# A change to a kernel

A Trainium2 kernel in Tile for eight cores. Each change is traced through the code before it is run; then its result is given, and at the end why.

## The inputs

From the reference program:

~~~python
D_MODEL = 1024
BATCH = 1
SEQ = 256
DEPTH = 2
ROPE_THETA = 500000.0
NORM_EPS = 1e-6
LN_EPS = 1e-5
Q_BLOCK = 128
N_EVEN = (DEPTH + 1) // 2
N_ODD = DEPTH // 2
A_WIDTH = D_MODEL // 2
A_QK_DIM = 64
A_HEADS = A_WIDTH // (2 * A_QK_DIM)
A_V_DIM = 2 * A_QK_DIM
A_ROT = A_QK_DIM // 4
B_WIDTH = D_MODEL // 2
B_GROUPS = 4
B_GROUP_CH = B_WIDTH // B_GROUPS
B_CHUNK = 128
EVEN_IN = 3 * A_WIDTH + 2 * B_WIDTH
C_WIDTH = D_MODEL // 2
C_WINDOWS = (2, 4, 8, 16)
C_GROUPS = len(C_WINDOWS)
C_GROUP_CH = C_WIDTH // C_GROUPS
D_HEADS = 8
D_NOPE = 64
D_ROPE = 32
D_V = 64
D_Q_RANK = 384
D_KV_RANK = 256
D_WIDTH = D_HEADS * D_V
ODD_IN = C_WIDTH + D_Q_RANK + D_KV_RANK + D_ROPE
FFN_DENSE = 2816
N_EXPERTS = 8
TOP_K = 2
FFN_EXPERT = 3584
kernel_name = "hybrid_diffattn_sgu_pool_mla_moe"
~~~

## The kernel

This version passes the check below. Parts that the changes do not touch are left out, as marked.

~~~python
import math
import ml_dtypes
import numpy as np
import concourse.bass as bass
import concourse.tile as tile
from concourse import mybir
BF = mybir.dt.bfloat16
FH = mybir.dt.float16
F32 = mybir.dt.float32
I32 = mybir.dt.int32
U32 = mybir.dt.uint32
OP = mybir.AluOpType
AF = mybir.ActivationFunctionType
AX = mybir.AxisListType
GROUPS = [list(range(8))]
ALL8 = ("core_a", "core_b", "hbm")
QUAD = ("core_a", "core_b")
NEG = -1.0e9
def input_shard_spec():
    return {
        "norm_ffn_even": (None, ALL8),
        "norm_mix_odd": (None, ALL8),
# ... lines 23 to 40 left out
def _rope(rot):
    pos = np.arange(256, dtype=np.float32)
    inv = (np.float32(500000.0) ** (-np.arange(0, rot, 2, dtype=np.float32) / np.float32(rot))).astype(np.float32)
    ang = (pos[:, None] * inv[None, :]).astype(np.float32)
    return np.cos(ang).astype(np.float32), np.sin(ang).astype(np.float32)
def _constants():
    i = np.arange(128)
    cf = {}
    cosd, sind = _rope(32)
    cosd, sind = cosd.reshape(2, 128, 16), sind.reshape(2, 128, 16)
    cf["rope"] = np.concatenate([np.concatenate([cosd[c], cosd[c], -sind[c], sind[c]], 1) for c in range(2)], 1)
    cf["p4"] = np.broadcast_to((4.0 * (i % 16))[:, None], (128, 2))
    cf["bsum"] = ((i[:, None] // 4) == (i[None, :] // 4)).astype(np.float32)
    cosa, sina = _rope(16)
    pb, pf = [], []
    for r in range(8):
        g, c = r // 2, r % 2
        w = (2, 4, 8, 16)[g]
        t = np.arange(256)[:, None]
        s = (c * 128 + i)[None, :]
        cnt = np.minimum(s + 1, w)
        band = np.where((t <= s) & (t > s - w), 1.0 / cnt, 0.0) - (t == s)
        band = band.reshape(2, 128, 128).transpose(1, 0, 2).reshape(128, 256)
        kind = np.zeros((128, 2), np.float32)
        if 1 <= r < 5:
            kind[0:96, 0] = 1.0
        elif r >= 5:
            kind[0:96 if r < 7 else 64, 1] = 1.0
        pb.append(np.concatenate([band.astype(np.float16).view(ml_dtypes.bfloat16),
                                  kind.astype(ml_dtypes.bfloat16)], axis=1))
        own4 = np.where(i // 16 == r, 4.0 * (i % 16), -4096.0).astype(np.float32)
        own, oth = slice(c * 128, c * 128 + 128), slice(128 - c * 128, 256 - c * 128)
        pf.append(np.concatenate([x for q in (own, oth) for x in (cosa[q], cosa[q], -sina[q], sina[q])] + [np.full((128, 4), r, np.float32), np.repeat(own4[:, None], 2, axis=1), np.full((128, 2), 0.0 if c else NEG, np.float32)], axis=1))
    return cf, np.concatenate(pb, 0), np.concatenate(pf, 0)
class Ordered:
    def __init__(self, tc, eng):
        self._tc, self._eng = tc, eng
    def __getattr__(self, name):
        f = getattr(self._eng, name)
        def call(*a, **k):
            r = f(*a, **k)
            if hasattr(r, "ins"):
                self._tc.keep_in_program_order(r)
            return r
        return call
class Exchange:
    def __init__(self, tc, outs):
        self._cm = tc.collective(replica_groups=GROUPS, shared_outs=outs, sems=len(outs))
        self._cc = self._cm.__enter__()
        self._next = 0
    def send(self, out, in_, **pattern):
        sem = self._cc.sems[self._next]
        self._next += 1
        return sem, self._cc.remote_dma_broadcast_einops(out, in_, remote_sem=sem, **pattern), out
    def wait(self, sent):
        sem, inc, out = sent
        self._cc.wait_inc(sem, inc, acquire=[out])
    def swap(self, out, in_, **pattern):
        self.wait(self.send(out, in_, **pattern))
    def close(self):
        self._cm.__exit__(None, None, None)
def kernel(tc, ins, outs):
    nc = tc.nc
    cf, pb, pf = _constants()
    def pack(parts, dt):
        offs, o = {}, 0
        for k, v in parts.items():
            offs[k] = (o, o + v.shape[1])
            o += v.shape[1]
        return offs, np.ascontiguousarray(np.concatenate([v.astype(dt) for v in parts.values()], axis=1))
# ... lines 111 to 114 left out
    pid = nc.partition_id()
    c_ = pid % 2
    g_ = pid // 2
    V, S, T = Ordered(tc, nc.vector), Ordered(tc, nc.scalar), Ordered(tc, nc.tensor)
    G = Ordered(tc, nc.gpsimd)
    def load(out, in_, eng=None):
        return (eng or nc.sync).dma_start(out=out, in_=in_)
    def stream(out, in_, after=None):
        d = nc.sync.dma_start(out=out, in_=in_)
        if after is not None:
            tc.add_manual_dep(
                d.ins, after.ins.name,
                mybir.DependencyInfo(mybir.DependencyClass.Sync, mybir.DependencyReason.DATA),
                reason="keep the exchange ahead of the loads",
            )
        return d
    with tc.tile_pool(name="const", bufs=1) as kp, tc.tile_pool(name="ring", bufs=7) as wp:
        def kt(shape, dt, name):
            return kp.tile(shape, dt, name=name)
        diff = kt([128, 128], F32, "diff")
# ... lines 135 to 137 left out
        fw = kt([128, 512], BF, "fw")
# ... lines 139 to 142 left out
        CF = kt([128, cf_np.shape[1]], F32, "CF")
        PF = kt([128, pf.shape[1]], F32, "PF")
        ident = kt([128, 128], BF, "ident")
        identh = kt([128, 128], FH, "identh")
# ... lines 147 to 149 left out
        V.tensor_scalar(out=ident[:], in0=diff[:], scalar1=0.0, scalar2=None, op0=OP.is_equal)
        V.tensor_scalar(out=identh[:], in0=diff[:], scalar1=0.0, scalar2=None, op0=OP.is_equal)
        V.tensor_scalar(out=lt_[:], in0=diff[:], scalar1=0.0, scalar2=None, op0=OP.is_gt)
        V.tensor_scalar(out=le_[:], in0=diff[:], scalar1=0.0, scalar2=None, op0=OP.is_ge)
        V.tensor_scalar(out=tri[:], in0=diff[:], scalar1=0.0, scalar2=NEG, op0=OP.is_gt, op1=OP.mult)
        consts = {"ident": ident, "identh": identh, "lt": lt_, "le": le_, "tri": tri, "iota1": iota1}
        kb = lambda n: consts[n][:]
        kf = lambda n: CF[:, cf_off[n][0]:cf_off[n][1]]
        h1T = [kt([128, 128], F32, f"h1T{c}") for c in range(2)]
        h2T = [kt([128, 128], F32, f"h2T{c}") for c in range(2)]
        with_nc = nc.allow_non_contiguous_dma(reason="small vectors")
        with_nc.__enter__()
        vecf = kt([128, 20], F32, "vecf")
        rw = kt([128, 8], BF, "rw")
        rwf = kt([128, 8], F32, "rwf")
        fg = kt([128, 256], BF, "fg")
        mhalf = kt([128, 8], F32, "mhalf")
        V.memset(mhalf[:], -0.5)
        eps = kt([128, 1], F32, "eps")
        V.memset(eps[:], 1e-6)
        def fill(dst, n):
            for _ in range(n):
                T.matmul(dst, lhsT=fw[:, 0:128], rhs=fw[:], start=True, stop=True, skip_group_check=True)
        def rpow(out, in_, n):
            G.tensor_tensor(out=out, in0=in_, in1=mhalf[:, 0:n], op=OP.pow)
        NCH = 7
        wgc, wuc, wdq = [None] * NCH, [None] * NCH, [None] * 4
        def slot(pool, name):
            return pool.tile([128, 8192], BF, name=name, tag="slot")
        pieces = []
        def kbytes(ap):
            return 2 * int(np.prod(ap.shape)) / 1000.0 * (1.83 if ap.shape[-1] < 256 else 1.0)
        def gu_alloc(ch):
            t = slot(wp, f"gu{ch}")
            wgc[ch] = t[:, 0:4096].rearrange("p (k f) -> p k f", k=8)
            wuc[ch] = t[:, 4096:8192].rearrange("p (k f) -> p k f", k=8)
            fs = slice(ch * 512, ch * 512 + 512)
            for dst, src in ((wgc[ch], ins["moe_wg"]), (wuc[ch], ins["moe_wu"])):
                v = src[0, 0, :, fs].rearrange("(k p) f -> p k f", p=128)
                for h in range(4):
                    pieces.append((dst[:, 2 * h:2 * h + 2, :], v[:, 2 * h:2 * h + 2, :]))
        def dn_alloc(pool, b):
            t = slot(pool, f"dn{b}")
            wdq[b] = t[:, 0:7168].rearrange("p (k d) -> p k d", k=28)
            v = ins["moe_wd"][0, 0, :, b * 256:b * 256 + 256].rearrange("(k p) d -> p k d", p=128)
            cuts = (0, 7, 14, 21, 24, 27, 28) if b == 3 else (0, 7, 14, 21, 28)
            for lo, hi in zip(cuts, cuts[1:]):
                pieces.append((wdq[b][:, lo:hi, :], v[:, lo:hi, :]))
        def window(kb_, after):
            while pieces and (kb_ is None or kb_ >= 0.5 * kbytes(pieces[0][0])):
                if kb_ is not None:
                    kb_ -= kbytes(pieces[0][0])
                stream(*pieces.pop(0), after=after)
        with tc.tile_pool(name="early", bufs=1) as ep, \
                tc.tile_pool(name="ps", bufs=7, space=bass.MemoryType.PSUM) as pp, \
                tc.tile_pool(name="psf", bufs=1, space=bass.MemoryType.PSUM) as fp:
            def et(shape, dt, name, tag=None, bufs=None):
                kw = {"tag": tag, "bufs": bufs} if tag else {}
                return ep.tile(shape, dt, name=name, **kw)
            def bank(dt=F32):
                return pp.tile([128, 512 if dt == F32 else 1024], dt, name="ps")
# ... lines 211 to 215 left out
            GP = G
# ... lines 217 to 224 left out
            for j in (4, 0, 1, 3, 2):
                src = we[:, bass.ds(g_ * 128 + 512 * j, 128)]
                load(win[:, :, j * 128:j * 128 + 128], src.rearrange("(k p) f -> p k f", p=128),
                     nc.scalar if j in (4, 1, 2) else nc.sync)
            load(rows[0:1, :], ins["norm_ffn_even"][0:1, :], GP)
            load(rows[1:2, :], ins["norm_mix_odd"][0:1, :], GP)
            load(rows[2:3, :], ins["pool_scale"][0:1, :], GP)
            load(rows[3:4, :], ins["sgu_b"][0, 0:1, :], GP)
            load(rows[4:12, :], ins["norm_ffn_odd"][0, :].rearrange("(k p) -> k p", p=128), GP)
            PB = et([128, 258], BF, "PB")
            lm = et([128, 4, 64], BF, "lm")
            bc = et([128, 3, 128], BF, "bc")
            sw = et([128, 128], BF, "sw")
            load(sw[:], ins["sgu_w"][0, 0, :, :])
            load(bc[:, 0, :], ins["sgu_ln_g"][0:1, :].partition_broadcast(128).rearrange("q a f -> q (a f)"))
            load(bc[:, 1, :], ins["sgu_ln_b"][0:1, :].partition_broadcast(128).rearrange("q a f -> q (a f)"))
            xsl = et([128, 2, 128], BF, "xsl")
            load(xsl[:], ins["x"][0, :, bass.ds(pid * 128, 128)].rearrange("(c p) f -> p c f", p=128))
            wo = et([128, 8, 128], BF, "wo")
            load(wo[:], ins["w_out_even"][0].rearrange("(k p) f -> p k f", p=128))
            for j, n in enumerate(("lam_q1", "lam_k1", "lam_q2", "lam_k2")):
                load(lm[:, j, :], ins[n][0:1, :].partition_broadcast(128).rearrange("q a f -> q (a f)"))
            load(bc[:, 2, :], ins["subln_g"][0:1, :].partition_broadcast(128).rearrange("q a f -> q (a f)"))
            ffw = slot(wp, "ffw")
            wgu = [ffw[:, i * 2816:i * 2816 + 2816].rearrange("p (k f) -> p k f", k=8) for i in range(2)]
            load(wgu[0], ins["ffn_wg"][0].rearrange("(k p) f -> p k f", p=128))
            load(wgu[1], ins["ffn_wu"][0].rearrange("(k p) f -> p k f", p=128))
            load(wd[:, 0:2, :], ins["ffn_wd"][0, 0:256, :].rearrange("(k p) f -> p k f", p=128))
            wio = ins["w_in_odd"][0]
            wx = et([128, 8, 128], BF, "wx")
            wl = et([128, 8, 96], BF, "wl")
            wuq = et([96, 4, 96], BF, "wuq")
            wkv = et([96, 3, 128], BF, "wkv")
            wuqg = et([96, 4, 96], FH, "wuqg")
            wkvg = et([96, 3, 128], FH, "wkvg")
            pw = et([128, 128], BF, "pw")
            woc = et([128, 4, 128], BF, "woc")
            wod = et([128, 8, 128], BF, "wod")
            wo_ = ins["w_out_odd"][0]
            load(wl[:], wio[:, bass.ds((pid * 7 // 8) * 96 + 512, 96)].rearrange("(k p) f -> p k f", p=128))
            late = [
                (wx[:], wio[:, bass.ds(g_ * 128, 128)].rearrange("(k p) f -> p k f", p=128)),
                (PB[:], d_pb[bass.ds(pid * 128, 128), :]),
                (CF[:], d_cf[:, :]),
                (wuq[:], ins["w_uq"][0].rearrange("(k p) f -> p k f", p=96)),
                (wkv[:, 0:2], ins["w_ukv"][0, 0:192].rearrange("(k p) f -> p k f", p=96)),
                (wkv[0:64, 2], ins["w_ukv"][0, 192:256, :]),
                (pw[:], ins["pool_w"][0, 0, :, :]),
                (rw[:], ins["router"][0]),
                (woc[:], wo_[0:512, :].rearrange("(k p) f -> p k f", p=128)),
                (wod[0:64], wo_[512:1024, :].rearrange("(k p) f -> p k f", p=64)),
                (wod[64:128], wo_[512:1024, :].rearrange("(k p) f -> p k f", p=64)),
                (fg[:], ins["final_norm"].rearrange("(b f) -> b f", b=4).unsqueeze(0).to_broadcast([32, 4, 256])),
            ]
            pieces.extend(late)
            for ch in range(6):
                gu_alloc(ch)
            ident, identh = kb("ident"), kb("identh")
            ones1 = ones[:, 0:1]
            fb = fp.tile([128, 512], F32, name="fb")
            gmf = et([128, 8], F32, "gmf")
            gff = vecf[:, 4:12]
            mask_a = et([128, 128], BF, "mask_a")
            band = PB[:, 0:256].bitcast(FH).rearrange("p (j s) -> p j s", j=2)
# ... lines 289 to 299 left out
            def xpose(h, xx):
                ps = bank(BF)
                for k in range(8):
                    T.transpose(ps[:, k * 128:k * 128 + 128], xx[:, k * 128:k * 128 + 128], ident)
                V.tensor_tensor(out=xT[:, h], in0=ps[:].rearrange("p (k t) -> p k t", k=8),
                                in1=gmf[:].unsqueeze(2).to_broadcast([128, 8, 128]), op=OP.mult)
            def rstd(h, xx):
                S.activation(out=junk[:], in_=xx[:], func=AF.Square, accum_out=st[:, h:h + 1])
                V.tensor_scalar(out=st[:, 2 + h:3 + h], in0=st[:, h:h + 1], scalar1=1.0 / 1024, scalar2=1e-6, op0=OP.mult, op1=OP.add)
                rpow(rst[:, h:h + 1], st[:, 2 + h:3 + h], 1)
            def proj(dst, h, j):
                for k in range(8):
                    T.matmul(dst, lhsT=xT[:, h, k], rhs=win[:, k, j * 128:j * 128 + 128], start=k == 0, stop=k == 7)
            fill(fb[:], 4)
            pgm = bank(BF)
            T.transpose(pgm[:, 0:8], gm[:], ident[0:8, 0:8])
            V.tensor_copy(gmf[:], pgm[:, 0:8])
            xpose(0, x_own)
            xpose(1, x_oth)
            fill(fb[:], 4)
            rstd(0, x_own)
            V.tensor_scalar(out=mask_a[:], in0=ones[:], scalar1=PF[:, 70:71], scalar2=None, op0=OP.mult)
            rstd(1, x_oth)
            V.tensor_scalar(out=rst[:, 2:3], in0=rst[:, 0:1], scalar1=0.125, scalar2=None, op0=OP.mult)
            load(rows[12:16, 0:96], ins["q_norm_g"][0, :].rearrange("(k p) -> k p", p=96), GP)
            load(rows[16:18, 0:96], ins["kv_norm_g"][0, 0:192].rearrange("(k p) -> k p", p=96), GP)
            load(rows[18:19, 0:64], ins["kv_norm_g"][0:1, 192:256], GP)
            load(rows[19:20, :], ins["norm_ffn_odd"][0:1, bass.ds(pid * 128, 128)], GP)
            proj(p_vb[:, 0:128], 0, 4)
            gv = et([128, 128], F32, "gv")
            gu = et([128, 128], F32, "gu")
            lns = et([128, 2], F32, "lns")
            S.activation(out=gv[:], in_=p_vb[:, 0:128], func=AF.Gelu_apprx_tanh, scale=rst[:, 0:1], accum_out=lns[:, 0:1])
            S.activation(out=junk[:, 0:128], in_=gv[:], func=AF.Square, accum_out=lns[:, 1:2])
            x1.swap(lnr[:].bitcast(U32), lns[:].bitcast(U32), repeat="R p f -> S p R f")
            def rope(dst, src, scal, C, Sn, n, half, name):
                t1 = et([128, n, 2 * half], F32, "rt" + name)
                t2 = et([128, n, 2 * half], F32, "ru" + name)
                bcst = lambda ap: ap.unsqueeze(1).to_broadcast([128, n, ap.shape[-1]])
                V.scalar_tensor_tensor(out=t1[:], in0=src, scalar=scal, in1=bcst(C), op0=OP.mult, op1=OP.mult)
                V.scalar_tensor_tensor(out=t2[:, :, 0:half], in0=src[:, :, half:], scalar=scal, in1=bcst(Sn[:, 0:half]), op0=OP.mult, op1=OP.mult)
                V.scalar_tensor_tensor(out=t2[:, :, half:], in0=src[:, :, 0:half], scalar=scal, in1=bcst(Sn[:, half:]), op0=OP.mult, op1=OP.mult)
                V.tensor_tensor(out=dst, in0=t1[:], in1=t2[:], op=OP.add)
# ... lines 343 to 346 left out
            def head_in(j, src, h, sc_):
                sv_ = src.rearrange("p (b d) -> p b d", d=64)
                S.activation(out=qkb[:, j, :, 16:64], in_=sv_[:, :, 16:64], func=AF.Copy, scale=rst[:, sc_:sc_ + 1])
                rope(qkb[:, j, :, 0:16], sv_[:, :, 0:16], rst[:, sc_:sc_ + 1], PF[:, 32 * h:32 * h + 16], PF[:, 32 * h + 16:32 * h + 32], 2, 8, f"a{j}")
# ... lines 351 to 390 left out
            vn = et([128, 128], FH, "vn")
            V.scalar_tensor_tensor(out=vn[:], in0=gv[:], scalar=lv[:, 1:2], in1=bc[:, 1, :], op0=OP.mult, op1=OP.add)
            lp = et([128, 2, 64], F32, "lp")
            lss = et([128, 4], F32, "lss")
            nlam = et([128, 1], F32, "nlam")
            wsT = et([128, 128], BF, "wsT")
            proj(p_v[:, 0:128], 0, 2)
            proj(p_v[:, 128:256], 1, 2)
            T.transpose(pw_[:, 0:128], sw[:], ident)
            S.activation(out=vv[:, 0, :], in_=p_v[:, 0:128], func=AF.Copy, scale=rst[:, 0:1])
            S.activation(out=vv[:, 1, :], in_=p_v[:, 128:256], func=AF.Copy, scale=rst[:, 1:2])
            T.transpose(pw_[:, 128:148], rows[:], ident[0:20, 0:20])
            ptx = [pt2[:, 0:256], p_q[:].bitcast(FH)[:, 0:256]]
            for i in range(2):
                for j in range(2):
                    T.transpose(ptx[i][:, j * 128:j * 128 + 128], ex[:, i, j * 128:j * 128 + 128], identh)
            V.reciprocal(rl[:], ls[:])
            for i in range(2):
                V.tensor_copy(pT[:, i], ptx[i])
            V.tensor_copy(vecf[:], pw_[:, 128:148])
            V.tensor_tensor(out=lp[:], in0=lm[:].rearrange("p (a b) d -> p a b d", b=2)[:, :, 0, :],
                            in1=lm[:].rearrange("p (a b) d -> p a b d", b=2)[:, :, 1, :], op=OP.mult)
            V.tensor_reduce(out=lss[:, 0:2], in_=lp[:], axis=AX.X, op=OP.add)
            V.tensor_tensor(out=wsT[:], in0=pw_[:, 0:128], in1=kb("le"), op=OP.mult)
            S.activation(out=lss[:, 2:4], in_=lss[:, 0:2], func=AF.Exp)
            for i in range(2):
                for j in range(2):
# ... lines 418 to 421 left out
            V.tensor_tensor(out=nlam[:], in0=lss[:, 3:4], in1=lss[:, 2:3], op=OP.subtract)
            V.scalar_tensor_tensor(out=rl[:, 1:2], in0=nlam[:], scalar=-0.2, in1=rl[:, 1:2], op0=OP.add, op1=OP.mult)
            oa = et([128, 128], F32, "oa")
            V.tensor_scalar(out=oa[:], in0=po[:, 0:128], scalar1=rl[:, 0:1], scalar2=None, op0=OP.mult)
            V.scalar_tensor_tensor(out=oa[:], in0=po[:, 128:256], scalar=rl[:, 1:2], in1=oa[:], op0=OP.mult, op1=OP.add)
            oss = et([128, 2], F32, "oss")
            S.activation(out=junk[:, 128:256], in_=oa[:], func=AF.Square, accum_out=oss[:, 0:1])
            cat = et([128, 2, 128], FH, "cat")
            V.scalar_tensor_tensor(out=cat[:, 1, :], in0=pm[:, 0:128], scalar=vecf[:, 3:4], in1=gu[:], op0=OP.add, op1=OP.mult)
            V.tensor_scalar(out=oss[:, 1:2], in0=oss[:, 0:1], scalar1=1.0 / 81.92, scalar2=1e-6 / 0.64, op0=OP.mult, op1=OP.add)
            ors = et([128, 1], F32, "ors")
            rpow(ors[:], oss[:, 1:2], 1)
            V.tensor_tensor(out=oa[:], in0=oa[:], in1=bc[:, 2, :], op=OP.mult)
            pc = bank(FH)
            catT = et([128, 2, 128], FH, "catT")
            T.transpose(pc[:, 128:256], cat[:, 1, :], identh)
            S.copy(out=catT[:, 1], in_=pc[:, 128:256])
            fill(fb[:], 2)
            V.tensor_scalar(out=cat[:, 0, :], in0=oa[:], scalar1=ors[:, 0:1], scalar2=None, op0=OP.mult)
            T.transpose(pc[:, 0:128], cat[:, 0, :], identh)
            i_cat = V.tensor_copy(catT[:, 0], pc[:, 0:128])
            window(950, i_cat)
            x1.swap(catR[:], catT[:], repeat="R p a f -> S p R a f")
            ph = [bank(), bank()]
            for c in range(2):
                T.matmul(ph[c][:, 0:128], lhsT=xsl[:, c, :], rhs=ident, start=True, stop=False, skip_group_check=True)
            fill(fb[:], 8)
            for c in range(2):
                for j in range(8):
                    kind, g = j // 4, j % 4
                    T.matmul(ph[c][:, 0:128], lhsT=wo[:, j, :], rhs=catR[:, 2 * g + c, kind, :], start=False, stop=j == 7, skip_group_check=True)
            def send_slice(src, hT, gain, name, npiece, nfill, xch, rcv):
                snd = et([128, 260], FH, "snd" + name)
                sq = [et([128, 128], BF, f"sq{name}{c}") for c in range(2)]
                pq = bank()
                for c in range(2):
                    S.activation(out=sq[c][:], in_=src[c], func=AF.Square)
                    V.tensor_scalar(out=snd[:, c * 128:c * 128 + 128], in0=src[c], scalar1=gain, scalar2=None, op0=OP.mult)
                    T.matmul(pq[:, c:c + 1], lhsT=sq[c][:], rhs=ones1, start=True, stop=True)
                window(npiece, V.tensor_copy(snd[:, 256:260].bitcast(F32), pq[:, 0:2]))
                if hT is not None:
                    for c in range(2):
                        S.copy(out=hT[c][:], in_=src[c])
                fill(fb[:], nfill)
                xch.swap(rcv.bitcast(U32), snd[:].bitcast(U32), repeat="R p f -> S p R f")
                ss = et([128, 4], F32, "ss" + name)
                V.tensor_reduce(out=ss[:, 0:2], in_=rcv.bitcast(F32)[:, :, 128:130].rearrange("p r c -> p c r"),
                                axis=AX.X, op=OP.add)
                V.tensor_scalar(out=ss[:, 0:2], in0=ss[:, 0:2], scalar1=1.0 / 1024, scalar2=1e-6, op0=OP.mult, op1=OP.add)
                rpow(ss[:, 2:4], ss[:, 0:2], 2)
                return rcv, ss[:, 2:4], ss[:, 0:2]
# ... lines 473 to 487 left out
            def gu_mm(c, i):
                for k in range(8):
                    T.matmul(pgu[2 * c + i][:, 0:352], lhsT=r1[:, k, c * 128:c * 128 + 128], rhs=wgu[i][:, k, :], start=k == 0, stop=k == 7)
            def gu_act(c):
                sg = et([128, 352], F32, f"sg{c}")
                S.activation(out=sg[:], in_=pgu[2 * c][:, 0:352], func=AF.Silu, scale=rs1[:, c:c + 1])
                V.scalar_tensor_tensor(out=hm[c][:, 0:352], in0=pgu[2 * c + 1][:, 0:352], scalar=rs1[:, c:c + 1], in1=sg[:], op0=OP.mult, op1=OP.mult)
            def hid_t(c):
                for f in range(3):
                    T.transpose(pt3[:, c * 384 + f * 128:c * 384 + f * 128 + 128], hm[c][:, f * 128:f * 128 + 128], identh)
                V.tensor_copy(hT[:, :, c * 128:c * 128 + 128], pt3[:, c * 384:c * 384 + 384].rearrange("p (f t) -> p f t", f=3))
# ... lines 499 to 508 left out
            def dn_mm(c, dd):
                for e in range(2):
                    d = 2 * dd + e
                    for f in range(3):
                        n = 128 if f < 2 else 96
                        T.matmul(pye(dd, e)[:, c * 128:c * 128 + 128], lhsT=wd[0:n, f, d * 128:d * 128 + 128],
                                 rhs=hT[0:n, f, c * 128:c * 128 + 128], start=f == 0, stop=f == 2)
# ... lines 516 to 611 left out
            k2 = et([128, 2, 2, 32], F32, "k2")
            rtab = kf("rope").rearrange("p (c t h) -> p c t h", c=2, t=2)
            def rope2(eng, a):
                eng.tensor_tensor(out=k1[:, a], in0=rr_[:, a], in1=rtab[:, :, 0, :], op=OP.mult)
                eng.tensor_tensor(out=k2[:, a, :, 0:16], in0=rr_[:, a, :, 16:32], in1=rtab[:, :, 1, 0:16], op=OP.mult)
                eng.tensor_tensor(out=k2[:, a, :, 16:32], in0=rr_[:, a, :, 0:16], in1=rtab[:, :, 1, 16:32], op=OP.mult)
                eng.tensor_tensor(out=qb[:, a, :, 64:96], in0=k1[:, a], in1=k2[:, a], op=OP.add)
            for c in range(2):
                S.activation(out=rr_[:, 1, c, :], in_=pkp[:, c * 32:c * 32 + 32], func=AF.Copy, scale=rs2[:, c:c + 1])
            rope2(V, 1)
            S.copy(out=pl[:], in_=ppl[:, 0:128])
            poc = ppl
            T.matmul(poc[:, 128:256], lhsT=pw[:], rhs=pl[:], start=True, stop=True)
            for c in range(2):
                S.activation(out=rr_[:, 0, c, :], in_=pqk[:, c * 96 + 64:c * 96 + 96], func=AF.Copy, scale=sv[:, c:c + 1])
            for c in range(2):
                S.activation(out=qb[:, 0, c, 0:64], in_=pqk[:, c * 96:c * 96 + 64], func=AF.Copy, scale=sv[:, c:c + 1])
            for c in range(2):
                V.tensor_scalar(out=qb[:, 1, c, 0:64], in0=pkv[:, c * 128:c * 128 + 64], scalar1=sv[:, 2 + c:3 + c], scalar2=None, op0=OP.mult)
# ... lines 631 to 634 left out
            for a in range(2):
                for c in range(2):
                    T.transpose(pt4[a][0:96, c * 128:c * 128 + 128], qb[:, a, c, :], identh)
            S.copy(out=qT[:, 0:256], in_=pt4[0][0:96, 0:256])
            V.tensor_copy(qT[:, 256:512], pt4[1][0:96, 0:256])
            fill(fb[:], 1)
            T.matmul(ps2[:, 0:128], lhsT=qT[:, 0:128], rhs=qT[:, 256:384], start=False, stop=False, skip_group_check=True)
            T.matmul(ps2[:, 128:384], lhsT=qT[:, 128:256], rhs=qT[:, 256:512], start=False, stop=True, skip_group_check=True)
            fill(fb[:], 6)
            nm2 = et([128, 2], F32, "nm2")
# ... lines 645 to 647 left out
            pr2 = et([128, 384], FH, "pr2")
            pT2 = et([128, 384], FH, "pT2")
            spans = ((0, 128), (128, 384))
            for c, (lo, hi) in enumerate(spans):
                V.tensor_reduce(out=nm2[:, c:c + 1], in_=ps2[:, lo:hi], axis=AX.X, op=OP.max, negate=True)
                S.activation(out=ex2[:, lo:hi], in_=ps2[:, lo:hi], func=AF.Exp, bias=nm2[:, c:c + 1], scale=1.0, accum_out=ls2[:, c:c + 1])
            S.activation(out=mx[:, 0:128], in_=poc[:, 128:256], func=AF.Copy, scale=vecf[:, 2:3])
            for c in range(2):
                S.activation(out=vd[:, c, :], in_=pkv[:, c * 128 + 64:c * 128 + 128], func=AF.Copy, scale=sv[:, 2 + c:3 + c])
            pt5 = [pt4[0], bank(FH)]
            for c, (lo, hi) in enumerate(spans):
                V.reciprocal(rl2[:, c:c + 1], ls2[:, c:c + 1])
                V.tensor_scalar(out=pr2[:, lo:hi], in0=ex2[:, lo:hi], scalar1=rl2[:, c:c + 1], scalar2=None, op0=OP.mult)
                for j in range(lo // 128, hi // 128):
                    T.transpose(pt5[c][:, j * 128:j * 128 + 128], pr2[:, j * 128:j * 128 + 128], identh)
            S.copy(out=pT2[:, 0:128], in_=pt5[0][:, 0:128])
            V.tensor_copy(pT2[:, 128:384], pt5[1][:, 128:384])
            po0, po1 = bank(), bank()
            fill(fb[:], 2)
            T.matmul(po0[0:64, 0:128], lhsT=vd[:, 0, :], rhs=pT2[:, 0:128], start=True, stop=True)
            S.copy(out=mx[0:64, 128:256], in_=po0[0:64, 0:128])
            T.matmul(po1[64:128, 0:128], lhsT=vd[:, 0, :], rhs=pT2[:, 128:256], start=True, stop=False)
            T.matmul(po1[64:128, 0:128], lhsT=vd[:, 1, :], rhs=pT2[:, 256:384], start=False, stop=True)
            i_mx = V.tensor_copy(mx[64:128, 128:256], po1[64:128, 0:128])
            window(1440, i_mx)
            fill(fb[:], 10)
            x3.swap(mr[:], mx[:], repeat="R p f -> S p R f")
            p3c = [bank(), bank()]
            h3T = [et([128, 128], F32, f"h3T{c}") for c in range(2)]
            h3b = [et([128, 128], FH, f"h3b{c}") for c in range(2)]
            sq3 = [et([128, 128], BF, f"sq3{c}") for c in range(2)]
            snd3 = et([128, 256], FH, "snd3")
            lg = et([128, 18], F32, "lg")
            pl3 = bank()
            pt6 = bank(FH)
            for c in range(2):
                for g in range(4):
                    T.matmul(p3c[c][:, 0:128], lhsT=woc[:, g, :], rhs=mr[:, 2 * g + c, 0:128], start=g == 0, stop=False)
            for h in range(8):
                for c in range(2):
                    T.matmul(p3c[c][:, 0:128], lhsT=wod[64 * c:64 * c + 64, h, :], rhs=mr[64 * c:64 * c + 64, h, 128:256],
                             start=False, stop=h == 7)
            for c in range(2):
                V.tensor_tensor(out=h3T[c][:], in0=p3c[c][:, 0:128], in1=h2T[c][:], op=OP.add)
                S.activation(out=sq3[c][:], in_=h3T[c][:], func=AF.Square)
            for c in range(2):
                S.copy(out=h3b[c][:], in_=h3T[c][:])
            fill(fb[:], 2)
            for c in range(2):
                T.matmul(pl3[:, c * 9:c * 9 + 8], lhsT=h3T[c][:], rhs=rwf[:], start=True, stop=True)
                T.matmul(pl3[:, c * 9 + 8:c * 9 + 9], lhsT=sq3[c][:], rhs=ones1, start=True, stop=True)
            V.tensor_copy(lg[:], pl3[:, 0:18])
            for c in range(2):
                T.transpose(pt6[:, c * 128:c * 128 + 128], h3b[c][:], identh)
            i_s3 = V.tensor_copy(snd3[:], pt6[:, 0:256])
            window(None, i_s3)
# ... lines 704 to 740 left out
            P = [kt([128, 256], FH, f"P{c}") for c in range(2)]
# ... lines 742 to 746 left out
        with tc.tile_pool(name="late", bufs=1) as lp_, \
                tc.tile_pool(name="acc", bufs=1, space=bass.MemoryType.PSUM) as ap, \
                tc.tile_pool(name="ps2", bufs=4, space=bass.MemoryType.PSUM) as pp, \
                tc.tile_pool(name="ring2", bufs=2) as wp2:
            def lt(shape, dt, name, **kw):
                return lp_.tile(shape, dt, name=name, **kw)
            def bank(dt=F32):
                return pp.tile([128, 512 if dt == F32 else 1024], dt, name="pq")
# ... lines 755 to 762 left out
            yacc = [ap.tile([128, 512], F32, name=f"ya{d}") for d in range(4)]
# ... lines 764 to 767 left out
            for k in range(8):
                if k % 2:
                    V.tensor_scalar(out=xg[:, k, :], in0=pg8[k][:, 0:256], scalar1=gff[:, k:k + 1], scalar2=None, op0=OP.mult)
                else:
                    S.activation(out=xg[:, k, :], in_=pg8[k][:, 0:256], func=AF.Copy, scale=gff[:, k:k + 1])
            S.activation(out=th[:], in_=dz[:], func=AF.Tanh, scale=0.5)
            S.activation(out=warm[:], in_=th[:], func=AF.Silu)
            ne = nc.tensor.value_load(cnt[0:1, 0:1], min_val=1, max_val=256)
            nh = nc.tensor.value_load(cnt[0:1, 1:2], min_val=0, max_val=255) + 1
            sr, sh = nc.tensor.shape_register(0), nc.tensor.shape_register(1)
            nc.tensor.move_shape([sr], [[(1, ne)]])
            nc.tensor.move_shape([sh], [[(1, nh)]])
            hb = lt([128, 28, 256], BF, "hb")
            dyn = lambda ap: ap.shape_from_register(sr)
            dynh = lambda ap: ap.shape_from_register(sh)
            PT = lt([128, 2, 2, 128], FH, "PT")
            for f in range(28):
                ch, fo = f // 4, f % 4
                ps = pq4[f % 4]
                for w_, o in ((wgc[ch], 0), (wuc[ch], 256)):
                    for k in range(8):
                        st_ = f < 4 and k == 0
                        oo, ii = ps[:, o:o + 256], xg[:, k, :]
                        T.matmul(oo if st_ else dyn(oo), lhsT=w_[:, k, fo * 128:fo * 128 + 128], rhs=ii if st_ else dyn(ii),
                                 start=k == 0, stop=k == 7, skip_group_check=True)
                sg = lt([128, 256], F32, "sg", bufs=3)
                S.activation(out=sg[:], in_=ps[:, 0:256], func=AF.Silu)
                V.tensor_tensor(out=hb[:, f, :], in0=sg[:], in1=ps[:, 256:512], op=OP.mult)
                if 9 <= f < 17:
                    b, c = (f - 9) // 2, (f - 9) % 2
                    for q, pos4 in ((0, kf("p4")[:, 0:1]), (1, PF[:, 68:69])):
                        V.tensor_scalar(out=fold[:, q, b, c, :], in0=io1[:, 0:128], scalar1=-float(64 * c + b + 1),
                                        scalar2=pos4, op0=OP.add, op1=OP.is_equal)
                if f == 5:
                    ga = kt([128, 2], F32, "ga")
                    gate = kt([128, 2], F32, "gate")
                    V.tensor_tensor(out=ga[:], in0=s12[:, :, 0], in1=s12[:, :, 1], op=OP.subtract)
                    V.tensor_tensor(out=ga[:], in0=ga[:], in1=th[:], op=OP.mult)
                    V.tensor_tensor(out=ga[:], in0=ga[:], in1=sel[:], op=OP.add)
                    V.tensor_scalar(out=gate[:], in0=ga[:], scalar1=0.5, scalar2=None, op0=OP.mult)
                    for c in range(2):
                        V.tensor_scalar(out=Pg[:, c, :], in0=io1, scalar1=pos[:, c:c + 1], scalar2=gate[:, c:c + 1], op0=OP.is_equal, op1=OP.mult)
                if f == 8:
                    ptp = pq4[3][:].bitcast(FH)
                    for s in range(2):
                        for c in range(2):
                            j = 2 * s + c
                            T.transpose(ptp[:, j * 128:j * 128 + 128], Pg[:, c, s * 128:s * 128 + 128], kb("identh"))
                    V.tensor_copy(PT[:].rearrange("p s c t -> p (s c t)"), ptp[:, 0:512])
            S.activation(out=warm[:], in_=rs3[:], func=AF.Sqrt)
            part_a = lt([128, 2, 768], BF, "part_a")
            part_b = lt([128, 2, 256], BF, "part_b")
            rr_a = lt([128, 2, 768], BF, "rr_a")
            rr_b = lt([128, 2, 256], BF, "rr_b")
            def scatter(b, ys, dst):
                for c in range(2):
                    T.matmul(pq4[2 + c][:, 0:256], lhsT=PT[:, 0, c, :], rhs=ys[:, 0, :], start=True, stop=False, skip_group_check=True)
                    T.matmul(dynh(pq4[2 + c][:, 0:256]), lhsT=PT[:, 1, c, :], rhs=dynh(ys[:, 1, :]), start=False, stop=True, skip_group_check=True)
                S.copy(out=dst[:, 0, :], in_=pq4[2][:, 0:256])
                V.tensor_copy(dst[:, 1, :], pq4[3][:, 0:256])
# ... lines 828 to 841 left out
            def rows_out(b, src):
                ysb[b] = lt([128, 2, 256], BF, "ys", bufs=2)
                S.copy(out=ysb[b][:, 0, :], in_=src[0])
                V.tensor_copy(ysb[b][:, 1, :], src[1])
            def to_rows(b, yT):
                pys = [pq4[s][:].bitcast(BF) for s in range(2)]
                for s in range(2):
                    for e in range(2):
                        T.transpose(pys[s][:, e * 128:e * 128 + 128], yT[:, e, s * 128:s * 128 + 128], kb("ident"))
                rows_out(b, [p[:, 0:256] for p in pys])
            def down_tm(lo, hi, first, last):
                for f in range(lo, hi):
                    T.matmul(yacc[0][:, 0:256], lhsT=hb[:, f, 0:128], rhs=wdq[3][:, f, :], start=f == first, stop=f == last, skip_group_check=True)
                    oo, ii = yacc[1][:, 0:256], wdq[3][:, f, :]
                    T.matmul(oo if f == first else dynh(oo), lhsT=hb[:, f, 128:256], rhs=ii if f == first else dynh(ii),
                             start=f == first, stop=f == last, skip_group_check=True)
# ... lines 858 to 881 left out
            for b in range(4):
                for c in range(2):
                    T.matmul(pz[:, 0:256], lhsT=fold[:, 0, b, c, :], rhs=rr_b[:, c, :] if b == 3 else rr_a[:, c, b * 256:b * 256 + 256],
                             start=False, stop=b == 3 and c == 1, skip_group_check=True)
                if b == 2:
                    fill(yacc[0][:], 2)
            jz = lt([128, 256], F32, "jz")
            zg = lt([128, 256], F32, "zg")
            sz = lt([128, 2], F32, "sz")
            rz = lt([128, 1], F32, "rz")
            oz = lt([128, 256], BF, "oz")
            S.activation(out=jz[:], in_=pz[:, 0:256], func=AF.Square, accum_out=sz[:, 0:1])
            pzs = yacc[3]
            T.matmul(pzs[:, 0:1], lhsT=kf("bsum"), rhs=sz[:, 0:1], start=True, stop=True)
            V.tensor_tensor(out=zg[:], in0=pz[:, 0:256], in1=fg[:], op=OP.mult)
            S.activation(out=sz[:, 1:2], in_=pzs[:, 0:1], func=AF.Sqrt, scale=1.0 / 1024, bias=eps[:, 0:1])
            V.reciprocal(rz[:], sz[:, 1:2])
            V.tensor_scalar(out=oz[:, 0:144], in0=zg[:, 0:144], scalar1=rz[:, 0:1], scalar2=None, op0=OP.mult)
            S.activation(out=oz[:, 144:256], in_=zg[:, 144:256], func=AF.Copy, scale=rz[:, 0:1])
            ov = outs[0][0].rearrange("(c r p) (b f) -> c (p b) r f", c=2, r=8, b=4)
            so = [x4.send(og[h, :, :], oz[h, :], repeat="R p f -> S p R f") for h in halves]
            for each in so:
                x4.wait(each)
            x4.close()
            for c, h in enumerate(halves):
                load(ov[c], og[h, :, :], nc.sync if c else nc.scalar)
~~~

## The check

Each version is built for the chip and then run in the instruction-level simulator with its race detector on. The run must end, and the outputs must be finite and agree with the reference within bounds. A version can fail by a data race, a semaphore race, a deadlock, NaN or inf, wrong values, a read of memory that it has not written, or a refusal by the build. The simulator fills memory that was never written with NaN and refuses most reads of bytes that still belong to an earlier tile. Tile gives a tile its slot at its first write; tiles of one tag take their slots in the order in which the code first writes them, while other ready work may be reordered; a deadlock over slots is found when the kernel is built. The race detector takes semaphore waits and drains, with what follows from them, as order. Queue order serves between TensorE's matmuls and transposes, except in the row-tile case below; on another engine it does not order a compute instruction's write after an earlier compute instruction's read, whatever the distance. It also counts as data races, when nothing orders them, two engines on one PSUM bank and 32-partition quadrant, reads included; two matmuls from different row tiles of one tiling mode into one bank and quadrant; and two Pool instructions in which different Q7 cores both read or both write the same 16 partitions, the cores being counted from each operand's start partition. A wait on an engine's compute instruction covers its earlier compute instructions. Most reads of SBUF or PSUM bytes last written under another tensor's name are refused, padding included.

## Change 1, to the kernel above

~~~diff
--- before.py
+++ after.py
@@ -49,8 +49,6 @@
     cosd, sind = _rope(32)
     cosd, sind = cosd.reshape(2, 128, 16), sind.reshape(2, 128, 16)
     cf["rope"] = np.concatenate([np.concatenate([cosd[c], cosd[c], -sind[c], sind[c]], 1) for c in range(2)], 1)
-    cf["p4"] = np.broadcast_to((4.0 * (i % 16))[:, None], (128, 2))
-    cf["bsum"] = ((i[:, None] // 4) == (i[None, :] // 4)).astype(np.float32)
     cosa, sina = _rope(16)
     pb, pf = [], []
     for r in range(8):
@@ -70,7 +68,8 @@
                                   kind.astype(ml_dtypes.bfloat16)], axis=1))
         own4 = np.where(i // 16 == r, 4.0 * (i % 16), -4096.0).astype(np.float32)
         own, oth = slice(c * 128, c * 128 + 128), slice(128 - c * 128, 256 - c * 128)
-        pf.append(np.concatenate([x for q in (own, oth) for x in (cosa[q], cosa[q], -sina[q], sina[q])] + [np.full((128, 4), r, np.float32), np.repeat(own4[:, None], 2, axis=1), np.full((128, 2), 0.0 if c else NEG, np.float32)], axis=1))
+        pf.append(np.concatenate([x for q in (own, oth) for x in (cosa[q], cosa[q], -sina[q], sina[q])] + [np.full((128, 4), r, np.float32), np.repeat(own4[:, None], 2, axis=1), np.full((128, 2), 0.0 if c else NEG, np.float32),
+                                                                                            np.repeat((4.0 * (i % 16)).astype(np.float32)[:, None], 2, axis=1), np.repeat((i % 4 - 1.5).astype(np.float32)[:, None], 2, axis=1)], axis=1))
     return cf, np.concatenate(pb, 0), np.concatenate(pf, 0)
 class Ordered:
     def __init__(self, tc, eng):
@@ -239,9 +238,9 @@
             load(bc[:, 0, :], ins["sgu_ln_g"][0:1, :].partition_broadcast(128).rearrange("q a f -> q (a f)"))
             load(bc[:, 1, :], ins["sgu_ln_b"][0:1, :].partition_broadcast(128).rearrange("q a f -> q (a f)"))
             xsl = et([128, 2, 128], BF, "xsl")
-            load(xsl[:], ins["x"][0, :, bass.ds(pid * 128, 128)].rearrange("(c p) f -> p c f", p=128))
-            wo = et([128, 8, 128], BF, "wo")
-            load(wo[:], ins["w_out_even"][0].rearrange("(k p) f -> p k f", p=128))
+            wo = et([128, 4, 256], BF, "wo")
+            for a in range(2):
+                load(wo[64 * a:64 * a + 64], ins["w_out_even"][0, 512 * a:512 * a + 512, :].rearrange("(g f e) n -> f g (e n)", g=4, e=2))
             for j, n in enumerate(("lam_q1", "lam_k1", "lam_q2", "lam_k2")):
                 load(lm[:, j, :], ins[n][0:1, :].partition_broadcast(128).rearrange("q a f -> q (a f)"))
             load(bc[:, 2, :], ins["subln_g"][0:1, :].partition_broadcast(128).rearrange("q a f -> q (a f)"))
@@ -258,8 +257,8 @@
             wuqg = et([96, 4, 96], FH, "wuqg")
             wkvg = et([96, 3, 128], FH, "wkvg")
             pw = et([128, 128], BF, "pw")
-            woc = et([128, 4, 128], BF, "woc")
-            wod = et([128, 8, 128], BF, "wod")
+            wod = et([128, 1024], BF, "wod")
+            vps = et([64, 2], F32, "vps")
             wo_ = ins["w_out_odd"][0]
             load(wl[:], wio[:, bass.ds((pid * 7 // 8) * 96 + 512, 96)].rearrange("(k p) f -> p k f", p=128))
             late = [
@@ -271,9 +270,8 @@
                 (wkv[0:64, 2], ins["w_ukv"][0, 192:256, :]),
                 (pw[:], ins["pool_w"][0, 0, :, :]),
                 (rw[:], ins["router"][0]),
-                (woc[:], wo_[0:512, :].rearrange("(k p) f -> p k f", p=128)),
-                (wod[0:64], wo_[512:1024, :].rearrange("(k p) f -> p k f", p=64)),
-                (wod[64:128], wo_[512:1024, :].rearrange("(k p) f -> p k f", p=64)),
+                (wod[0:64].rearrange("p (g n) -> p g n", g=4), wo_[0:512, :].rearrange("(g f e) n -> f g (e n)", g=4, e=2)),
+                (wod[64:128].rearrange("p (h n) -> p h n", h=8), wo_[512:1024, :].rearrange("(h f) n -> f h n", h=8)),
                 (fg[:], ins["final_norm"].rearrange("(b f) -> b f", b=4).unsqueeze(0).to_broadcast([32, 4, 256])),
             ]
             pieces.extend(late)
@@ -320,6 +318,8 @@
             rstd(0, x_own)
             V.tensor_scalar(out=mask_a[:], in0=ones[:], scalar1=PF[:, 70:71], scalar2=None, op0=OP.mult)
             rstd(1, x_oth)
+            V.tensor_copy(xsl[:, bass.ds(c_, 1), :].rearrange("p a f -> p (a f)"), x_own[:, bass.ds(pid * 128, 128)])
+            V.tensor_copy(xsl[:, bass.ds(1 - c_, 1), :].rearrange("p a f -> p (a f)"), x_oth[:, bass.ds(pid * 128, 128)])
             V.tensor_scalar(out=rst[:, 2:3], in0=rst[:, 0:1], scalar1=0.125, scalar2=None, op0=OP.mult)
             load(rows[12:16, 0:96], ins["q_norm_g"][0, :].rearrange("(k p) -> k p", p=96), GP)
             load(rows[16:18, 0:96], ins["kv_norm_g"][0, 0:192].rearrange("(k p) -> k p", p=96), GP)
@@ -400,6 +400,8 @@
             S.activation(out=vv[:, 0, :], in_=p_v[:, 0:128], func=AF.Copy, scale=rst[:, 0:1])
             S.activation(out=vv[:, 1, :], in_=p_v[:, 128:256], func=AF.Copy, scale=rst[:, 1:2])
             T.transpose(pw_[:, 128:148], rows[:], ident[0:20, 0:20])
+            for e in range(2):
+                T.transpose(pw_[0:64, 148 + 20 * e:168 + 20 * e], rows[:].rearrange("p (f e) -> p e f", e=2)[:, e, :], ident[0:20, 0:20])
             ptx = [pt2[:, 0:256], p_q[:].bitcast(FH)[:, 0:256]]
             for i in range(2):
                 for j in range(2):
@@ -408,6 +410,7 @@
             for i in range(2):
                 V.tensor_copy(pT[:, i], ptx[i])
             V.tensor_copy(vecf[:], pw_[:, 128:148])
+            V.tensor_copy(vps[:], pw_[0:64, 148:188].rearrange("p (e v) -> p v e", e=2)[:, 2, :])
             V.tensor_tensor(out=lp[:], in0=lm[:].rearrange("p (a b) d -> p a b d", b=2)[:, :, 0, :],
                             in1=lm[:].rearrange("p (a b) d -> p a b d", b=2)[:, :, 1, :], op=OP.mult)
             V.tensor_reduce(out=lss[:, 0:2], in_=lp[:], axis=AX.X, op=OP.add)
@@ -434,12 +437,15 @@
             V.tensor_tensor(out=oa[:], in0=oa[:], in1=bc[:, 2, :], op=OP.mult)
             pc = bank(FH)
             catT = et([128, 2, 128], FH, "catT")
-            T.transpose(pc[:, 128:256], cat[:, 1, :], identh)
-            S.copy(out=catT[:, 1], in_=pc[:, 128:256])
+            cat_e = lambda a, e: cat[:, a, :].rearrange("p (f e) -> p e f", e=2)[:, e, :]
+            for e in range(2):
+                T.transpose(pc[64:128, e * 128:e * 128 + 128], cat_e(1, e), identh)
+            S.copy(out=catT[64:128].rearrange("p e t -> p (e t)"), in_=pc[64:128, 0:256])
             fill(fb[:], 2)
             V.tensor_scalar(out=cat[:, 0, :], in0=oa[:], scalar1=ors[:, 0:1], scalar2=None, op0=OP.mult)
-            T.transpose(pc[:, 0:128], cat[:, 0, :], identh)
-            i_cat = V.tensor_copy(catT[:, 0], pc[:, 0:128])
+            for e in range(2):
+                T.transpose(pc[0:64, e * 128:e * 128 + 128], cat_e(0, e), identh)
+            i_cat = V.tensor_copy(catT[0:64].rearrange("p e t -> p (e t)"), pc[0:64, 0:256])
             window(950, i_cat)
             x1.swap(catR[:], catT[:], repeat="R p a f -> S p R a f")
             ph = [bank(), bank()]
@@ -448,8 +454,8 @@
             fill(fb[:], 8)
             for c in range(2):
                 for j in range(8):
-                    kind, g = j // 4, j % 4
-                    T.matmul(ph[c][:, 0:128], lhsT=wo[:, j, :], rhs=catR[:, 2 * g + c, kind, :], start=False, stop=j == 7, skip_group_check=True)
+                    g, e = j // 2, j % 2
+                    T.matmul(ph[c][:, 0:128], lhsT=wo[:, g, e * 128:e * 128 + 128], rhs=catR[:, 2 * g + c, e, :], start=False, stop=j == 7, skip_group_check=True)
             def send_slice(src, hT, gain, name, npiece, nfill, xch, rcv):
                 snd = et([128, 260], FH, "snd" + name)
                 sq = [et([128, 128], BF, f"sq{name}{c}") for c in range(2)]
@@ -621,7 +627,9 @@
             rope2(V, 1)
             S.copy(out=pl[:], in_=ppl[:, 0:128])
             poc = ppl
-            T.matmul(poc[:, 128:256], lhsT=pw[:], rhs=pl[:], start=True, stop=True)
+            for e in range(2):
+                T.matmul(poc[0:64, 128 + e * 128:256 + e * 128], lhsT=pw[:].rearrange("p (f e) -> p e f", e=2)[:, e, :], rhs=pl[:],
+                         start=True, stop=True, skip_group_check=True)
             for c in range(2):
                 S.activation(out=rr_[:, 0, c, :], in_=pqk[:, c * 96 + 64:c * 96 + 96], func=AF.Copy, scale=sv[:, c:c + 1])
             for c in range(2):
@@ -651,7 +659,8 @@
             for c, (lo, hi) in enumerate(spans):
                 V.tensor_reduce(out=nm2[:, c:c + 1], in_=ps2[:, lo:hi], axis=AX.X, op=OP.max, negate=True)
                 S.activation(out=ex2[:, lo:hi], in_=ps2[:, lo:hi], func=AF.Exp, bias=nm2[:, c:c + 1], scale=1.0, accum_out=ls2[:, c:c + 1])
-            S.activation(out=mx[:, 0:128], in_=poc[:, 128:256], func=AF.Copy, scale=vecf[:, 2:3])
+            for e in range(2):
+                S.activation(out=mx[0:64, e * 128:e * 128 + 128], in_=poc[0:64, 128 + e * 128:256 + e * 128], func=AF.Copy, scale=vps[:, e:e + 1])
             for c in range(2):
                 S.activation(out=vd[:, c, :], in_=pkv[:, c * 128 + 64:c * 128 + 128], func=AF.Copy, scale=sv[:, 2 + c:3 + c])
             pt5 = [pt4[0], bank(FH)]
@@ -664,8 +673,8 @@
             V.tensor_copy(pT2[:, 128:384], pt5[1][:, 128:384])
             po0, po1 = bank(), bank()
             fill(fb[:], 2)
-            T.matmul(po0[0:64, 0:128], lhsT=vd[:, 0, :], rhs=pT2[:, 0:128], start=True, stop=True)
-            S.copy(out=mx[0:64, 128:256], in_=po0[0:64, 0:128])
+            T.matmul(po0[64:128, 0:128], lhsT=vd[:, 0, :], rhs=pT2[:, 0:128], start=True, stop=True)
+            S.copy(out=mx[64:128, 0:128], in_=po0[64:128, 0:128])
             T.matmul(po1[64:128, 0:128], lhsT=vd[:, 0, :], rhs=pT2[:, 128:256], start=True, stop=False)
             T.matmul(po1[64:128, 0:128], lhsT=vd[:, 1, :], rhs=pT2[:, 256:384], start=False, stop=True)
             i_mx = V.tensor_copy(mx[64:128, 128:256], po1[64:128, 0:128])
@@ -680,13 +689,12 @@
             lg = et([128, 18], F32, "lg")
             pl3 = bank()
             pt6 = bank(FH)
-            for c in range(2):
-                for g in range(4):
-                    T.matmul(p3c[c][:, 0:128], lhsT=woc[:, g, :], rhs=mr[:, 2 * g + c, 0:128], start=g == 0, stop=False)
-            for h in range(8):
-                for c in range(2):
-                    T.matmul(p3c[c][:, 0:128], lhsT=wod[64 * c:64 * c + 64, h, :], rhs=mr[64 * c:64 * c + 64, h, 128:256],
-                             start=False, stop=h == 7)
+            for i in range(8):
+                for a, c in ((0, 0), (1, 1), (0, 1), (1, 0)):
+                    hs = slice(64 * a, 64 * a + 64)
+                    slot_, col = (i, c) if a else (2 * (i // 2) + c, i % 2)
+                    T.matmul(p3c[c][:, 0:128], lhsT=wod[hs, i * 128:i * 128 + 128], rhs=mr[hs, slot_, col * 128:col * 128 + 128],
+                             start=i == 0 and a == c, stop=i == 7 and a != c)
             for c in range(2):
                 V.tensor_tensor(out=h3T[c][:], in0=p3c[c][:, 0:128], in1=h2T[c][:], op=OP.add)
                 S.activation(out=sq3[c][:], in_=h3T[c][:], func=AF.Square)
@@ -781,6 +789,7 @@
             dyn = lambda ap: ap.shape_from_register(sr)
             dynh = lambda ap: ap.shape_from_register(sh)
             PT = lt([128, 2, 2, 128], FH, "PT")
+            bsum = lt([128, 128], F32, "bsum")
             for f in range(28):
                 ch, fo = f // 4, f % 4
                 ps = pq4[f % 4]
@@ -795,7 +804,7 @@
                 V.tensor_tensor(out=hb[:, f, :], in0=sg[:], in1=ps[:, 256:512], op=OP.mult)
                 if 9 <= f < 17:
                     b, c = (f - 9) // 2, (f - 9) % 2
-                    for q, pos4 in ((0, kf("p4")[:, 0:1]), (1, PF[:, 68:69])):
+                    for q, pos4 in ((0, PF[:, 72:73]), (1, PF[:, 68:69])):
                         V.tensor_scalar(out=fold[:, q, b, c, :], in0=io1[:, 0:128], scalar1=-float(64 * c + b + 1),
                                         scalar2=pos4, op0=OP.add, op1=OP.is_equal)
                 if f == 5:
@@ -807,6 +816,9 @@
                     V.tensor_scalar(out=gate[:], in0=ga[:], scalar1=0.5, scalar2=None, op0=OP.mult)
                     for c in range(2):
                         V.tensor_scalar(out=Pg[:, c, :], in0=io1, scalar1=pos[:, c:c + 1], scalar2=gate[:, c:c + 1], op0=OP.is_equal, op1=OP.mult)
+                if f == 20:
+                    V.tensor_scalar(out=bsum[:], in0=diff[:], scalar1=PF[:, 74:75], scalar2=0.0, op0=OP.add, op1=OP.abs_max)
+                    V.tensor_scalar(out=bsum[:], in0=bsum[:], scalar1=1.75, scalar2=None, op0=OP.is_le)
                 if f == 8:
                     ptp = pq4[3][:].bitcast(FH)
                     for s in range(2):
@@ -892,7 +904,7 @@
             oz = lt([128, 256], BF, "oz")
             S.activation(out=jz[:], in_=pz[:, 0:256], func=AF.Square, accum_out=sz[:, 0:1])
             pzs = yacc[3]
-            T.matmul(pzs[:, 0:1], lhsT=kf("bsum"), rhs=sz[:, 0:1], start=True, stop=True)
+            T.matmul(pzs[:, 0:1], lhsT=bsum[:], rhs=sz[:, 0:1], start=True, stop=True)
             V.tensor_tensor(out=zg[:], in0=pz[:, 0:256], in1=fg[:], op=OP.mult)
             S.activation(out=sz[:, 1:2], in_=pzs[:, 0:1], func=AF.Sqrt, scale=1.0 / 1024, bias=eps[:, 0:1])
             V.reciprocal(rz[:], sz[:, 1:2])
~~~

### Trace

1. Hunks in order.
 - Constants: `p4` and `bsum` leave `cf`; `pf` gains columns 72:74 and 74:76.
 - `xsl` loses its DMA; `wo` becomes [128, 4, 256] with two DMAs.
 - `woc` goes; `wod` becomes [128, 1024]; `vps` [64, 2] is new; two `late` pieces are recut.
 - Two VectorE copies fill `xsl` from `x_own`/`x_oth` at register offsets.
 - Two extra transposes go into `pw_[0:64, 148:188]`; a copy goes to `vps`.
 - `cat` transposes are split by channel parity into `pc[64:128]` and `pc[0:64]`; `catT` is read as parity by token.
 - First output projection: new indices into `wo` and `catR`.
 - Pool matmul is split into `poc[0:64, 128:256]` and `[0:64, 256:384]`; `mx[0:64]` gets both.
 - `po0` moves to partitions 64:128 and goes to `mx[64:128, 0:128]`.
 - The `p3c` accumulation becomes 8 × 4 matmuls of 64 rows.
 - `bsum` is computed at `f == 20`; `fold` and `pzs` use the new sources.

2. `pf` widths: two halves of 16+16 columns give 64, then 4 (64:68), `own4` 68:70, mask 70:72, p4 72:74, `i % 4 - 1.5` 74:76. `PF[:, 72:73]` and `PF[:, 74:75]` hit the intended columns, and `PF` is allocated from `pf.shape[1]`.

3. Does `bsum` equal the old mask? `tri` is NEG where `diff > 0`, so on causal scores `diff[p, j] = j - p`. Then `diff + p%4 - 1.5 = j - 4*(p//4) - 1.5`. For p=5: j=4..7 gives -1.5..1.5, j=3 gives -2.5, j=8 gives 2.5. `abs_max` with 0 gives the magnitude and `is_le 1.75` selects exactly the group. It is written at f=20, before `T.matmul(pzs[:, 0:1], lhsT=bsum[:]`. Values agree.

4. `xsl`: is it written under its own name before `T.matmul(ph[c][:, 0:128], lhsT=xsl[:, c, :]`? The copies write index `c_` and `1 - c_`: for pid=3, c_=1, so both halves are covered. `x_own` is the raw input, since `xpose` and `rstd` only read it, and columns pid*128 on are the same slice the DMA took. The lines that load `x_own` are left out; its use with `ident` says bf16 token rows.

5. `wo`: `"(g f e) n -> f g (e n)"` on 512 rows: 4 × 64 × 2 = 512; destination [64, 4, 256] with n=128. Partition 64a+f, group g, columns e*128+n hold row 512a + 128g + 2f + e. `cat_e(a, e)` takes columns 2f+e of [128, 128], giving [128, 64] inputs and a 64-partition output. Kind 0 goes to `catT[0:64]`, kind 1 to `catT[64:128]`. In the projection j=0 gives g=0, e=0; j=5 gives g=2, e=1; j=7 gives g=3, e=1. `lhsT=wo[:, g, ...]` contracts 128 rows, both kinds at once. The sums match the old ones.

6. Does ScalarE reading `pc[64:128]` meet TensorE writing `pc[0:64]`? Different quadrants of one bank, and the framework orders same-bank pairs of two engines in a tensor. Transposes into 2-byte slots have even counts and even starts, so each word pairs correctly.

7. `vps`: `rows[:].rearrange("p (f e) -> p e f")[:, e, :]` is [20, 64], giving `pw_[0:64, 148+20e : 168+20e]`. The starts 148 and 168 and the count 20 are even. The view `(e v) -> v e`, index 2, is row 2, `pool_scale`. It is [64, 2] and is written before the `mx` scale reads it.

8. Pool matmul: the e=1 `start=True` clears bits in the bank's quadrants 0-1, but bits only; the e=0 result is finished and its data stays, per the Trainium skill's PSUM page. Output channel 2f+e lands on partition f. `mx[0:64]` is fully written by the two activations, and `mx[64:128, 0:128]` and `[64:128, 128:256]` by the `po0` and `po1` copies. `po0[64:128]` and its reader use the same partitions.

9. `wod` sums: `wod[0:64]`, columns i*128, is g=i//2, e=i%2; `slot_ = 2*(i//2)+c`, `col = i%2`. `wod[64:128]`, columns i*128, is head i; slot i, `col = c`. For i=5, a=0, c=1: slot 5, col 1. The arithmetic is right.

10. `p3c` flags. The order per trip is (a,c) = (0,0), (1,1), (0,1), (1,0). For i=0: (0,0) starts bank `p3c[0]`, (1,1) starts `p3c[1]`. For i=7: (0,1) stops `p3c[1]`, (1,0) stops `p3c[0]`. Each bank has one start and one stop.

11. Which rows of the array do these matmuls use? `hs = slice(64 * a, 64 * a + 64)` puts both operands at partition 0 or at partition 64, with 64 rows: row tile 0 for a=0, row tile 64 for a=1, one tiling mode. M is 128, so the output covers all four quadrants.
 - `p3c[1]`, i=0: (1,1) from row tile 64, immediately followed by (0,1) from row tile 0.
 - `p3c[0]`, i=0: (0,0) from row tile 0, then (1,0) from row tile 64; next i=1 (0,0) from row tile 0 again.
 - The middle trip i=4 and the last trip i=7 repeat this.
 The removed code gave `wod[64 * c:64 * c + 64, ...]` to `p3c[c]`, so each bank took only one 64-row tile; its `woc` matmuls were full-height, another tiling mode.

12. Is there anything that orders (1,1) before (0,1)? Both sit on TensorE through `T`, and `keep_in_program_order` fixes issue order only. No other engine's instruction stands between them and no wait is written. The framework gives two TensorE instructions queue order only, which does not serve across row tiles. The Trainium skill's PSUM page says different row tiles may not access one PSUM bank at the same time, that software must synchronise them, and that two such writes raise the collision. The check counts exactly this pair. The suspicion leads to a failure.

13. Do other new pairs share the defect? The split transposes of `cat` contract 128 rows, the `rows` transposes 20 rows all from partition 0, the pool and `po0` matmuls 128 rows. None mixes row tiles in one bank.

14. Ranking. Values, flags, shapes and first writes all hold on the printed lines. The `p3c` loop puts row tiles 0 and 64 into both banks with nothing between, on every core and every schedule. The forecast is a data race on PSUM, met at the first `(1,1)`, `(0,1)` pair in `p3c[1]`.

Verdict before the run: it fails with a data race (chance of passing: 4 in 100).

### Result

The version failed with a data race.

~~~text
concourse.bass_interp.WorkerRaceCondition: Worker process crashed during simulation: 1 (exit code 1), 2 (exit code 1), 3 (exit code 1), 5 (exit code 1), 6 (exit code 1), 7 (exit code 1), 8 (exit code 1)
Worker 1 raised bass_rust.PsumBankConflict: PSUM bank conflict (core 0): PE WRITE(ps_922) and the earlier PE WRITE(ps_922) both use PSUM bank 3, partitions 0-31, and nothing orders them: the earlier instruction is PE instruction #732 and engine PE is only synchronized with PE instructions through #708. PSUM collision: two Tensor Engine matmuls from different row tiles (stationary operands at SBUF partitions 64 and 0, tiling mode 64x128) write the same PSUM bank quadrant (partitions 0-127 and 0-127) without ordering. The PE array runs different row tiles of one tiling mode concurrently; on trn2 [cut]
Prior Instruction I-934 :  PE Matmult out=[dt.float32@ps_922_set:[[512, 128], [1, 128]]] in=[dt.float16@mr_781_set+131200:[[2048, 64], [1, 128]], dt.bfloat16@wod_198_set+65536:[[1024, 64], [1, 128]]] start_tensor_calc=True stop_tensor_calc=False tile_size=(64, 128) tile_position=(64, 0) ldweights=False  layer=timed_kernel
Current Instruction I-935 :  PE Matmult out=[dt.float32@ps_922_set:[[512, 128], [1, 128]]] in=[dt.float16@mr_781_set+256:[[2048, 64], [1, 128]], dt.bfloat16@wod_198_set:[[1024, 64], [1, 128]]] start_tensor_calc=False stop_tensor_calc=False tile_size=(64, 128) tile_position=(0, 0) ldweights=False  layer=timed_kernel
Prior Instruction Traceback:
File "kernel.py", line 696, in kernel
T.matmul(p3c[c][:, 0:128], lhsT=wod[hs, i * 128:i * 128 + 128], rhs=mr[hs, slot_, col * 128:col * 128 + 128],
File "kernel.py", line 80, in call
r = f(*a, **k)
~~~

## Trying a fix

Steps 11 and 12 found it: I-934 at tile position (64, 0) and I-935 at (0, 0) write `ps_922`, bank 3, with PE synchronized only through #708. A repair must keep the halves' sums apart: one bank per pair of `a` and `c`, joined on VectorE.

~~~diff
--- before.py
+++ after.py
@@ -682,5 +682,5 @@
             fill(fb[:], 10)
             x3.swap(mr[:], mx[:], repeat="R p f -> S p R f")
-            p3c = [bank(), bank()]
+            p3c = [bank() for _ in range(4)]
             h3T = [et([128, 128], F32, f"h3T{c}") for c in range(2)]
             h3b = [et([128, 128], FH, f"h3b{c}") for c in range(2)]
@@ -694,8 +694,9 @@
                     hs = slice(64 * a, 64 * a + 64)
                     slot_, col = (i, c) if a else (2 * (i // 2) + c, i % 2)
-                    T.matmul(p3c[c][:, 0:128], lhsT=wod[hs, i * 128:i * 128 + 128], rhs=mr[hs, slot_, col * 128:col * 128 + 128],
-                             start=i == 0 and a == c, stop=i == 7 and a != c)
+                    T.matmul(p3c[2 * a + c][:, 0:128], lhsT=wod[hs, i * 128:i * 128 + 128], rhs=mr[hs, slot_, col * 128:col * 128 + 128],
+                             start=i == 0, stop=i == 7)
             for c in range(2):
                 V.tensor_tensor(out=h3T[c][:], in0=p3c[c][:, 0:128], in1=h2T[c][:], op=OP.add)
+                V.tensor_tensor(out=h3T[c][:], in0=p3c[2 + c][:, 0:128], in1=h3T[c][:], op=OP.add)
                 S.activation(out=sq3[c][:], in_=h3T[c][:], func=AF.Square)
             for c in range(2):
~~~

Each of the four banks now receives eight matmuls from one row tile, with its own start and stop, and each VectorE add reads one PSUM input. The ring of seven must hold these four at once; older banks still live in left-out lines could make that tight. A later fault, perhaps around the new `bsum`, may have been hidden. Both risks look modest. Chance of passing: 85 in 100.

The patched version stopped with an error in the simulator.

~~~text
concourse.bass_interp.WorkerFailure: Worker process crashed during simulation: 1 (exit code 1), 2 (exit code 1), 3 (exit code 1), 4 (exit code 1), 5 (exit code 1), 6 (exit code 1), 7 (exit code 1), 8 (exit code 1)
Worker 1 raised NotImplementedError: DVE TensorScalarPtr out=[dt.float32@bsum_1158_set:[[128, 128], [1, 128]]] in=[dt.float32@diff_107_set:[[128, 128], [1, 128]], dt.float32@PF_117_set+74:[[76, 128], [1, 1]], 0] op0=AluOpType.add reverse0=False op1=AluOpType.abs_max reverse1=False apply_transpose=False is_tensor_scalar_addr=False is_scalar_tensor_tensor=False is_tensor_tensor_scan=False negate_second_output=False  update:S[DVE_88]++1 layer=timed_kernel: abs_max has no VectorE implementation on trn2 (neuron-cc rejects it); use GpSimd
(The other workers' errors are in this exception's `raised`, and on stderr.)
~~~

### A second try, on top of the first

The run no longer reports the PSUM conflict and reaches a later instruction, so the first fault is gone and another one that it hid now shows. Worker 1 stops at the TensorScalarPtr that writes `bsum_1158` from `diff_107` and column 74 of `PF_117`: its `op1`, `abs_max`, has no VectorE implementation on trn2. Change 1 set it off with `V.tensor_scalar(out=bsum[:], in0=diff[:]` at `f == 20`; step 3 checked only its arithmetic. A repair can form the same mask from operations that VectorE has. Inside a group of four, `diff` plus the offset is ±0.5 or ±1.5; outside, its magnitude is at least 2.5. Negated squares are therefore at least -2.25 inside and at most -6.25 outside, so -3.0 separates them. No other printed line uses `abs_max`.

~~~diff
--- before.py
+++ after.py
@@ -819,6 +819,7 @@
                         V.tensor_scalar(out=Pg[:, c, :], in0=io1, scalar1=pos[:, c:c + 1], scalar2=gate[:, c:c + 1], op0=OP.is_equal, op1=OP.mult)
                 if f == 20:
-                    V.tensor_scalar(out=bsum[:], in0=diff[:], scalar1=PF[:, 74:75], scalar2=0.0, op0=OP.add, op1=OP.abs_max)
-                    V.tensor_scalar(out=bsum[:], in0=bsum[:], scalar1=1.75, scalar2=None, op0=OP.is_le)
+                    V.tensor_scalar(out=bsum[:], in0=diff[:], scalar1=PF[:, 74:75], scalar2=None, op0=OP.add)
+                    V.scalar_tensor_tensor(out=bsum[:], in0=bsum[:], scalar=-1.0, in1=bsum[:], op0=OP.mult, op1=OP.mult)
+                    V.tensor_scalar(out=bsum[:], in0=bsum[:], scalar1=-3.0, scalar2=None, op0=OP.is_ge)
                 if f == 8:
                     ptp = pq4[3][:].bitcast(FH)
~~~

The add, the two multiplications and `is_ge` all have counterparts on VectorE elsewhere in the kernel, and the small half-integers square exactly in fp32, so the mask stays exact. No tile is added, and the in-place updates follow an existing pattern with `oa`. What remains is a third hidden fault after `f == 20`, or a wrong value that only the final comparison shows; both look unlikely. Chance of passing: 88 in 100.

The patched version passed the check.

The pass confirms separate `p3c` banks and the squared mask together: the first try ran without the new mask and stopped at `abs_max`, the mask was never run without the separate banks, and the patched version was not run on a chip. The first try said that a repair must keep the halves' sums apart; a real wait between the row tiles would also order them. The patch cures both faults and keeps the change's layout, but takes two more banks of the seven and two VectorE adds, and one more VectorE instruction for `bsum`. The second try's reading of `diff` guesses at left-out lines; the passing values agree with it. No other printed line needs mending.

## Why change 1 failed

Two rules decide the case. By the Trainium skill's PSUM page, different row tiles must not write one bank and quadrant at the same time, and software has to order them; queue order on TensorE does not serve there. Before the change, `wod[64 * c:64 * c + 64, h, :]` gave each `p3c[c]` one 64-row tile, and the `woc` matmuls were full height.

The second rule came from the next message: an operation has to exist on the engine that issues it. On trn2 `abs_max` has none on VectorE, although the kernel was built with it. The removed `bsum` was a constant loaded with `CF`, so no engine had to compute it.

On a chip. A chip would be harmed: the PSUM page reports error 1004 at four or more fp32 columns per matmul, and these write 128 (not run).

The trace in hindsight. The forecast was right. Steps 11 and 12 decided it: two 64-row tiles per bank, with queue order alone between them.

The trace missed the second fault. Step 3 worked out what `abs_max` yields, and its arithmetic holds, but it did not ask whether VectorE has the operation on trn2. Step 14 therefore ranked one failure where there were two, the later one hidden by the first.

Step 4 rested on left-out lines for the loading of `x_own`, and step 3 inferred `diff` from `tri`. The failing version stopped before its values could be compared; the patched version passed, with its values within bounds.

To carry over. When matmuls accumulating into one PSUM tile are recut to fewer contraction rows, list the start partition of each operand for every bank: two row tiles of one tiling mode that write one bank and quadrant need separate banks or quadrants, or a real wait or an explicit drain between them. When a constant becomes a computation, check too that its engine has each operation.
